# A change to a kernel

A Trainium2 kernel in raw Bass. Each change is traced through the code before it is run; then its result is given, and at the end why.

## The inputs

From the reference program:

~~~python
D_MODEL = 1024
BATCH = 1
SEQ = 2048
DEPTH = 1
DEC_BATCH = 8
DEC_SEQ = 1
PAST_LEN = 2048
PAGE_SIZE = 128
HEAD_DIM = 64
N_HEADS = 8
D_ATT = N_HEADS * HEAD_DIM
D_CONV = D_MODEL - D_ATT
D_MIX = D_ATT + D_CONV
DILATED_CFGS = ((128, 1), (512, 4), (2048, 16))
WIN_MAX = max(w for w, _ in DILATED_CFGS)
ATT_BLK = 128
CONV_W = 31
NUM_BUCKETS = 32
MAX_DISTANCE = WIN_MAX
N_GROUPS = 4
EXPERTS_PER_GROUP = 8
N_EXPERTS = N_GROUPS * EXPERTS_PER_GROUP
TOP_K = 2
D_EXPERT = 512
EXPERT_BLK = 128
EPS = 1e-6
NEG_INF = -1e30
D_IN = 3 * D_ATT + 2 * D_CONV
kernel_name = 'hybrid_dilated_attn_conformer_conv_hmoe_step'
_drawn_inputs = setup_inputs
def setup_inputs(seed: int = 0) -> dict:
    key = jax.random.key(seed)
    ks = jax.random.split(key, 26)
    nrm = lambda k, s, sc: jax.random.normal(k, s, jnp.float32) * sc
    D = D_MODEL
    return {
        'x_prompt': nrm(ks[0], (BATCH, SEQ, D), 1.0),
        'x_sample': nrm(ks[1], (DEC_BATCH, DEC_SEQ, D), 1.0),
        'cache_k': nrm(ks[2], (DEPTH, DEC_BATCH, WIN_MAX, N_HEADS, HEAD_DIM), 1.0),
        'cache_v': nrm(ks[3], (DEPTH, DEC_BATCH, WIN_MAX, N_HEADS, HEAD_DIM), 1.0),
        'state_conv': nrm(ks[4], (DEPTH, DEC_BATCH, CONV_W - 1, D_CONV), 0.5),
        'c_prompt': nrm(ks[5], (BATCH, D), 1.0),
        'c_sample': nrm(ks[6], (DEC_BATCH, D), 1.0),
        'rel_bias': nrm(ks[7], (NUM_BUCKETS, N_HEADS), 0.1),
        'w_ada': nrm(ks[8], (DEPTH, D, 6 * D), 0.5 * D ** -0.5),
        'b_ada': nrm(ks[9], (DEPTH, 6 * D), 0.01),
        'g_norm1': 1.0 + nrm(ks[10], (DEPTH, D), 0.01),
        'w_in': nrm(ks[11], (DEPTH, D, D_IN), D ** -0.5),
        'conv_w': nrm(ks[12], (DEPTH, CONV_W, D_CONV), CONV_W ** -0.5),
        'conv_b': nrm(ks[13], (DEPTH, D_CONV), 0.01),
        'ln_g': 1.0 + nrm(ks[14], (DEPTH, D_CONV), 0.01),
        'ln_b': nrm(ks[15], (DEPTH, D_CONV), 0.01),
        'w_out': nrm(ks[16], (DEPTH, D_MIX, D), D_MIX ** -0.5),
        'g_norm2': 1.0 + nrm(ks[17], (DEPTH, D), 0.01),
        'w_router_group': nrm(ks[18], (DEPTH, D, N_GROUPS), D ** -0.5),
        'b_router_group': nrm(ks[19], (DEPTH, N_GROUPS), 0.01),
        'w_router_expert': nrm(ks[20], (DEPTH, D, N_EXPERTS), D ** -0.5),
        'b_router_expert': nrm(ks[21], (DEPTH, N_EXPERTS), 0.01),
        'w_expert_gate': nrm(ks[22], (DEPTH, N_EXPERTS, D, D_EXPERT), D ** -0.5),
        'w_expert_up': nrm(ks[23], (DEPTH, N_EXPERTS, D, D_EXPERT), D ** -0.5),
        'w_expert_down': nrm(ks[24], (DEPTH, N_EXPERTS, D_EXPERT, D), D_EXPERT ** -0.5),
        'g_final': 1.0 + nrm(ks[25], (D,), 0.01),
    }
def setup_inputs(seed=0):
    import zlib
    import numpy as np
    out = dict(_drawn_inputs(seed))
    spreads = {}
    factors = {'rel_bias': 8.0,
     'b_ada': 3.798,
     'g_norm1': 5.799,
     'conv_b': 8.0,
     'ln_g': 8.0,
     'ln_b': 8.0,
     'g_norm2': 7.69,
     'b_router_group': 8.0,
     'b_router_expert': 15.304,
     'g_final': 32.063}
    for name, (base, spread) in spreads.items():
        noise = np.random.default_rng([zlib.crc32(name.encode()), seed]).standard_normal(out[name].shape)
        drawn = base * np.exp(spread * noise) if base else spread * noise
        out[name] = jnp.asarray(drawn.astype(out[name].dtype))
    for name, factor in factors.items():
        out[name] = (out[name] * factor).astype(out[name].dtype)
    return out
~~~

## The kernel

This version passes the check below. Parts that the changes do not touch are left out, as marked.

~~~python
from contextlib import ExitStack
import math
import numpy as np
import concourse.bass as bass
import concourse.mybir as mybir
from concourse.alu_op_type import AluOpType as ALU
F32 = mybir.dt.float32
F32R = mybir.dt.float32r
I32 = mybir.dt.int32
U32 = mybir.dt.uint32
ACT = mybir.ActivationFunctionType
AX = mybir.AxisListType
ds = bass.ds
P = 128
SEQ = 2048
DEC = 8
D = 1024
KD = D // P
HEADS = 8
DH = 64
DATT = HEADS * DH
DCONV = D - DATT
KC = DCONV // P
DIN = 3 * DATT + 2 * DCONV
TAPS = 31
# ... lines 26 to 28 left out
BUCKETS = 32
GROUPS = 4
PER = 8
NEXP = GROUPS * PER
DEXP = 512
KF = DEXP // P
# ... lines 35 to 38 left out
ROWS = SEQ + DEC
CAP = (ROWS + P - 1) // P * P
MAXBLK = NEXP + (2 * ROWS) // P + 1
VEC = 384
NUMW = DATT + 2 * HEADS
def t5_bucket(dist):
    n = np.maximum(np.asarray(dist), 0)
    half = BUCKETS // 2
# ... lines 47 to 49 left out
def constant_columns():
# ... lines 51 to 73 left out
    parts["lower"] = np.tile((np.arange(NEXP)[None, :] < np.arange(NEXP)[:, None]).reshape(1, -1), (P, 1))
# ... lines 75 to 86 left out
    at, cols = {}, []
    n = 0
    for name, a in parts.items():
        at[name] = (n, a.shape[1])
        cols.append(np.asarray(a, np.float32))
        n += a.shape[1]
    return at, np.ascontiguousarray(np.concatenate(cols, axis=1))
def decoder_step(nc, t, const_at, stop_after=99):
    with ExitStack() as whole:
        def persistent(name, shape, dt=F32):
            return whole.enter_context(nc.sbuf_tensor(name, shape, dt))
        K = persistent("K", [P, t["constants"].shape[1]])
        def const(name, rows=P):
            n, w = const_at[name]
            return K[0:rows, n:n + w]
# ... lines 102 to 143 left out
    def sem(name):
        mine.append(nc.alloc_semaphore(name))
        return mine[-1]
# ... lines 147 to 151 left out
def setup_and_modulation(nc, t, dr, const, K, state, WIN_SB):
    NCH = 6 * D // 512
    with ExitStack() as ctx:
        def sb(name, shape, dt=F32):
            return ctx.enter_context(nc.sbuf_tensor(name, shape, dt))
        def ps(name, shape):
            return ctx.enter_context(nc.psum_tensor(name, shape, F32))
        sem = stage_semaphores(nc, ctx)
        CN = sb("CN", [P, D])
# ... lines 161 to 167 left out
        VE = sb("VE", [HEADS, 3 * VEC])
        Z = sb("Z", [P, NEXP * CAP // P], I32)
        TP = ps("TP0", [P, KD, P])
        MP = ps("MP0", [P, 2, 512])
        BP = ps("BP0", [P, 4, 512])
# ... lines 173 to 181 left out
        with nc.Block() as block:
# ... lines 183 to 228 left out
            def _(dve):
# ... lines 230 to 234 left out
                for b in range(3):
                    last = nc.vector.tensor_copy(VE[:, b * VEC:(b + 1) * VEC], BP[0:HEADS, b, 0:VEC])
# ... lines 237 to 244 left out
            def _(pe):
                pe.wait_ge(consts_in, 16)
                pe.wait_ge(silu_ready, 1)
                for k in range(KD):
                    last = nc.tensor.transpose(TP[:, k], CN[:, k * P:(k + 1) * P], const("ident"))
# ... lines 250 to 265 left out
def input_projection(nc, t, dr, const, WIN_SB):
    with ExitStack() as ctx:
        def sb(name, shape, dt=F32):
            return ctx.enter_context(nc.sbuf_tensor(name, shape, dt))
        def ps(name, shape):
            return ctx.enter_context(nc.psum_tensor(name, shape, F32))
        sem = stage_semaphores(nc, ctx)
# ... lines 273 to 277 left out
        CW, TAPW = sb("CW", [TAPS + 1, DCONV]), sb("TAPW", [P, KC, TAPS + 1])
        GEXT = sb("GEXT", [P, KC, TAPS - 1 + P])
        CONV = sb("CONV", [P, KC, P])
        TP = ps("TP1", [P, KD, P])
        PJ = ps("PJ", [P, 5, 512])
        GT = ps("GT", [P, KC, P])
        mods_in, gain_ready, taps_in = sem("mods_in"), sem("gain_ready"), sem("taps_in")
        taps_psum, taps_ready, ext_zero = sem("taps_psum"), sem("taps_ready"), sem("ext_zero")
        x_in, ssq_ready, ms_ready, rstd_ready = sem("x_in"), sem("ssq_ready"), sem("ms_ready"), sem("rstd_ready")
# ... lines 287 to 297 left out
        with nc.Block() as block:
            @block.sync
            def _(sp):
                for n, which in enumerate((1, 0)):
                    dst = (GAIN, SHIFT)[n]
# ... lines 303 to 436 left out
            def _(pe):
                pe.wait_ge(taps_in, 32)
                for c in range(KC):
                    last = nc.tensor.transpose(GT[:, c, 0:TAPS + 1], CW[:, c * P:(c + 1) * P], const("ident")[0:TAPS + 1, 0:TAPS + 1])
# ... lines 441 to 446 left out
                        mm = nc.tensor.transpose(TP[:, k], H[:, k * P:(k + 1) * P], const("ident"))
# ... lines 448 to 458 left out
                        mm = nc.tensor.transpose(GT[:, c], GLU[:, c * P:(c + 1) * P], const("ident"))
# ... lines 460 to 474 left out
def prompt_attention(nc, t, dr, const):
# ... lines 476 to 486 left out
    HH = HEADS // 2
    branch = [s[1] for s in segments for _ in range(s[2])]
    width = [s[0] for s in segments for _ in range(s[2])]
    shape = [(branch[g], width[g - 1] if g else 0, width[g], width[g + 1] if g + 1 < BLOCKS else 0) for g in range(BLOCKS)]
# ... lines 491 to 505 left out
    with ExitStack() as ctx:
        def sb(name, shape, dt=F32):
            return ctx.enter_context(nc.sbuf_tensor(name, shape, dt))
        def ps(name, shape):
            return ctx.enter_context(nc.psum_tensor(name, shape, F32))
        sem = stage_semaphores(nc, ctx)
# ... lines 512 to 532 left out
        with nc.Block() as block:
            @block.sync
            def _(sp):
# ... lines 536 to 539 left out
                def load(g, seg, j):
                    nk, b, _, r, n = seg
                    n1 = n(j)
                    own, first = (n1 * P, (n1 - nk + 1) * P) if isinstance(n1, int) else (sp.snap(n1 * P), sp.snap((n1 - nk + 1) * P))
# ... lines 544 to 563 left out
            def _(pool):
# ... lines 565 to 575 left out
                def store(g, seg, j):
                    nk, b, _, r, n = seg
                    n1 = n(j)
                    first = pool.snap(n1 * P) if not isinstance(n1, int) else n1 * P
# ... lines 580 to 587 left out
                for n, seg in enumerate(segments):
                    last = seg[2] - 1 if n == len(segments) - 1 else seg[2]
# ... lines 590 to 635 left out
            def _(act):
                def take_probs(g, nk):
                    for u in range(2):
                        act.wait_ge(p_turned, g * 4 + (u + 1) * 2 // nk)
                        nc.scalar.copy(PTS[:, u], TB[u][:]).then_inc(first_pt, 1)
# ... lines 641 to 653 left out
                def take_rows(g):
                    act.wait_ge(pv_done, g + 1)
                    wait(act, o_out, g * 16)
                    nc.scalar.copy(O[:], OP[:]).then_inc(o_taken, 1)
# ... lines 658 to 667 left out
            def _(pe):
# ... lines 669 to 671 left out
                        mm = nc.tensor.transpose(TQ[:, h], QN[:, h * P:(h + 1) * P], const("ident"))
                    mm.then_inc(q_turned, 1)
                def turn_k(g, nk, u):
                    if u == 0:
                        pe.wait_ge(k_in, g * 16 + 16)
                    for n in range(4):
                        pair, k = u * HH // nk + n // nk, n % nk
                        mm = nc.tensor.transpose(TB[u][:, n], KN[:, k, pair * P:(pair + 1) * P], const("ident"))
# ... lines 680 to 693 left out
                        mm = nc.tensor.transpose(TB[u % 2][:, n], PR[head // HH][:, head % HH, k * P:(k + 1) * P], const("ident"))
                    mm.then_inc(p_turned, 2 // nk)
                def values(g, nk, u):
# ... lines 697 to 700 left out
                    for n in range(4):
                        head, k = u * 4 // nk + n // nk, n % nk
                        cols = slice(head // 2 * P, head // 2 * P + P)
# ... lines 704 to 706 left out
                def round_(g, b, before, nk, behind):
# ... lines 708 to 716 left out
                    for n, u in enumerate(range(max(units - 2, 0), units)):
# ... lines 718 to 731 left out
def decode_mixers(nc, t, dr, const, state):
# ... lines 733 to 735 left out
    with ExitStack() as ctx:
        def sb(name, shape, dt=F32):
            return ctx.enter_context(nc.sbuf_tensor(name, shape, dt))
        def ps(name, shape):
            return ctx.enter_context(nc.psum_tensor(name, shape, F32))
        sem = stage_semaphores(nc, ctx)
        R = sb("DROWS", [DEC, 4, DATT])
# ... lines 743 to 746 left out
        P0, P8 = sb("P0", [BH, 1]), sb("P8", [DEC, HEADS])
        PTD, PB, OM = sb("PTD", [P, 3, BH]), sb("PB", [P, 3, HEADS]), sb("OM", [HEADS, DATT])
        ROW, ATT, A0 = sb("ROW", [1, DATT]), sb("ATT", [DEC, DATT]), sb("A0", [DEC, DATT])
        ST, CWR = sb("ST", [4 * TS, 2, DCONV]), sb("CWR", [4 * TS, DCONV])
        WL, CB, LG, LB = sb("WL", [DEC, DCONV]), sb("CB", [DEC, DCONV]), sb("LGD", [DEC, DCONV]), sb("LBD", [DEC, DCONV])
        CVN, BS, MV, VE, RS, TH = sb("CVN", [DEC, DCONV]), sb("BSD", [DEC, 6]), sb("MVD", [DEC, 2]), sb("VED", [DEC, 1]), sb("RSD", [DEC, 1]), sb("THD", [DEC, DCONV])
        MIX = sb("MIXD", [DEC, D])
        STP, PTP, OD, OR, CP = ps("STP", [BH, 3, P]), ps("PTP", [P, 3, BH]), ps("OD", [HEADS, DATT]), ps("OR", [P, DATT]), ps("CP", [DEC, DCONV])
        rows_in, conv_in, k_in, v_in = sem("rows_in"), sem("conv_in"), sem("dk_in"), sem("dv_in")
        mul_done, red_done, s_turned, s0_done, n0_out, n0_in = sem("mul_done"), sem("red_done"), sem("s_turned"), sem("s0_done"), sem("n0_out"), sem("n0_in")
        step, exp_ready, p0_ready, p0_out, p8_in = sem("softmax_step"), sem("dexp_ready"), sem("p0_ready"), sem("p0_out"), sem("p8_in")
        p_turned, ptd_ready, pb_ready, od_done, om_ready, or_done, row_ready, row_out, att_in = (sem("p_turned"), sem("ptd_ready"), sem("pb_ready"), sem("od_done"),
                                                                                               sem("om_ready"), sem("or_done"), sem("row_ready"), sem("row_out"), sem("att_in"))
        row_free = sem("row_free")
        cstep, conv_sum, var_ready, rs_ready, th_ready, mix_ready, mix_out, state_out = (sem("cstep"), sem("conv_sum"), sem("var_ready"), sem("rs_ready"), sem("th_ready"),
                                                                                        sem("mix_ready"), sem("mix_out"), sem("state_out"))
        with nc.Block() as block:
            @block.sync
            def _(sp):
                sp.dma_start(R[:], dr["dec"].rearrange("n b c -> b n c")).then_inc(rows_in, 16)
                with sp.Fori(0, DEC) as b:
                    sp.wait_ge(red_done, b + 1)
                    sp.dma_start(QB[:], dr["dec"][0, ds(b, 1), :].to_broadcast([P, DATT])).then_inc(k_in, 16)
                    for n, dil in enumerate(DILATIONS):
                        keys = t["cache_k"][ds(b, 1), (WIN - P * dil) * DATT:].rearrange("a (p x) -> (a p) x", p=P)[:, 0:DATT]
                        sp.dma_start(CK[:, n], keys).then_inc(k_in, 16)
                with sp.Fori(0, DEC) as b:
                    sp.wait_ge(od_done, b + 1)
                    for n, dil in enumerate(DILATIONS):
                        vals = t["cache_v"][ds(b, 1), (WIN - P * dil) * DATT:].rearrange("a (p x) -> (a p) x", p=P)[:, 0:DATT]
                        sp.dma_start(CV[:, n], vals).then_inc(v_in, 16)
            @block.gpsimd
            def _(pool):
                pool.dma_start(t["new_conv_sample"][:, 0:(TS - 1) * DCONV], t["state_conv"][:, DCONV:]).then_inc(state_out, 16)
                pool.dma_start(t["new_conv_sample"][:, (TS - 1) * DCONV:], dr["dec"][3]).then_inc(state_out, 16)
                for b in range(4):
                    pool.dma_start(CWR[b * TS:(b + 1) * TS, :], t["conv_w"][0, 0:TS, :]).then_inc(conv_in, 16)
                pool.dma_start(ST[:], t["state_conv"].rearrange("b (w c) -> (b w) c", w=TS).rearrange("(n r) c -> r n c", n=2)).then_inc(conv_in, 16)
                for dst, src in ((WL, t["conv_w"][0, TS:TAPS, :]), (CB, t["conv_b"]), (LG, t["ln_g"]), (LB, t["ln_b"])):
                    pool.dma_start(dst[:], src.to_broadcast([DEC, DCONV])).then_inc(conv_in, 16)
# ... lines 787 to 798 left out
                with pool.Fori(0, DEC) as b:
                    pool.wait_ge(row_ready, b + 1)
                    pool.dma_start(dr["mix"][ds(b, 1), 0:DATT], ROW[:]).then_inc(row_out, 16)
                    pool.wait_ge(row_out, b * 16 + 16)
                    pool.sem_inc(row_free, 1)
                pool.wait_ge(row_out, 16 * DEC)
                pool.dma_start(ATT[:], dr["mix"][:, 0:DATT]).then_inc(att_in, 16)
                pool.wait_ge(mix_ready, 2)
                pool.dma_start(dr["mix"], MIX[:]).then_inc(mix_out, 16)
                pool.wait_ge(mix_out, 16)
                pool.wait_ge(state_out, 32)
            @block.scalar
            def _(act):
                act.wait_ge(cstep, 8)
                nc.scalar.activation(TH[:], CVN[:], ACT.Tanh, scale=0.5).then_inc(th_ready, 1)
                act.wait_ge(step, 4)
                nc.scalar.activation(PE_[:], SS[:], ACT.Exp, bias=NMD[:], scale=1.0, accum_out=LD[:]).then_inc(exp_ready, 1)
            @block.vector
            def _(dve):
                dve.sem_inc(red_done, 1)
                dve.wait_ge(rows_in, 16)
                nc.vector.tensor_tensor(QK0[:], R[:, 0], R[:, 1], ALU.mult).then_inc(mul_done, 1)
                dve.wait_ge(mul_done, 1)
                nc.vector.tensor_reduce(S0[:], QK0[:].rearrange("b (h e) -> b h e", e=DH), AX.X, ALU.add).then_inc(s0_done, 1)
                dve.wait_ge(conv_in, 16 * 9)
                nc.vector.tensor_tensor(ST[:], ST[:], CWR[:, None, :].to_broadcast([4 * TS, 2, DCONV]), ALU.mult).then_inc(cstep, 1)
# ... lines 825 to 835 left out
                nc.vector.tensor_scalar(CVN[:], CVN[:], MV[:, 0:1], RS[:], ALU.subtract, ALU.mult).then_inc(cstep, 1)
# ... lines 837 to 842 left out
                with dve.Fori(0, DEC) as b:
                    dve.wait_ge(k_in, b * 64 + 64)
                    nc.vector.tensor_tensor(TMP[:], CK[:], QB[:, None, :].to_broadcast([P, 3, DATT]), ALU.mult).then_inc(mul_done, 1)
                    dve.wait_ge(mul_done, b + 2)
                    nc.vector.tensor_reduce(SC[:, :, ds(b * HEADS, HEADS)], TMP[:].rearrange("p n (h e) -> p n h e", e=DH), AX.X, ALU.add).then_inc(red_done, 1)
# ... lines 848 to 864 left out
                with dve.Fori(0, DEC) as b:
                    dve.wait_ge(od_done, b + 1)
                    nc.vector.tensor_copy(PB[:], PTD[:, :, ds(b * HEADS, HEADS)]).then_inc(pb_ready, 1)
# ... lines 868 to 874 left out
                nc.vector.tensor_tensor(A0[:].rearrange("b (h e) -> b h e", e=DH), R[:, 2].rearrange("b (h e) -> b h e", e=DH),
                                        P8[:, :, None].to_broadcast([DEC, HEADS, DH]), ALU.mult).then_inc(step, 1)
# ... lines 877 to 879 left out
            def _(pe):
                pe.sem_inc(od_done, 1)
                pe.sem_inc(row_free, 1)
# ... lines 883 to 888 left out
                    mm = nc.tensor.transpose(STP[:, n], SC[:, n], const("ident"))
# ... lines 890 to 892 left out
                    mm = nc.tensor.transpose(PTP[:, n], SS[:, n * P:(n + 1) * P], const("ident")[0:BH, 0:BH])
# ... lines 894 to 902 left out
def output_projection_and_routing(nc, t, dr, const, state):
# ... lines 904 to 910 left out
    def there(tile, last=TILES):
# ... lines 912 to 919 left out
    with ExitStack() as ctx:
        def sb(name, shape, dt=F32):
            return ctx.enter_context(nc.sbuf_tensor(name, shape, dt))
        def ps(name, shape):
            return ctx.enter_context(nc.psum_tensor(name, shape, F32))
        sem = stage_semaphores(nc, ctx)
# ... lines 926 to 931 left out
        BS, MV, VE, RS, Y, TH = sb("BS3", [P, 6]), sb("MV3", [P, 2]), sb("VE3", [P, 1]), sb("RS3", [P, 1]), sb("Y3", [P, DCONV]), sb("TH3", [P, DCONV])
# ... lines 933 to 944 left out
        weights_in, mods_in, gain_ready, preset = sem("w3_in"), sem("mods3_in"), sem("gain3_ready"), sem("preset")
        br_in, cc_in, x_in = sem("br_in"), sem("cc_in"), sem("x3_in")
# ... lines 947 to 957 left out
        with nc.Block() as block:
            @block.sync
            def _(sp):
                for n, (dst, part) in enumerate(((GATE, 2), (GAIN, 4), (SHIFT, 3))):
                    sp.dma_start(dst[:, 0], dr["mod"][DEC:DEC + 1, part * D:(part + 1) * D].to_broadcast([P, D])).then_inc(mods_in, 16)
                    sp.dma_start(dst[0:DEC, 1], dr["mod"][0:DEC, part * D:(part + 1) * D]).then_inc(mods_in, 16)
                sp.dma_start(G2[:], t["g_norm2"].to_broadcast([P, D])).then_inc(mods_in, 16)
                sp.dma_start(LNG[:], t["ln_g"].to_broadcast([P, DCONV])).then_inc(mods_in, 16)
                sp.dma_start(LNB[:], t["ln_b"].to_broadcast([P, DCONV])).then_inc(mods_in, 16)
                sp.dma_start(BR[:, 0:GROUPS], t["b_router_group"].to_broadcast([P, GROUPS])).then_inc(mods_in, 16)
                sp.dma_start(BR[:, GROUPS:], t["b_router_expert"].to_broadcast([P, NEXP])).then_inc(mods_in, 16)
                def load(i, row):
                    if not isinstance(i, int):
                        sp.sem_inc(loading, 1)
                    sp.dma_start(NB[:], dr["num"].rearrange("b s c -> s b c")[ds(row, P)]).then_inc(br_in, 16)
                    sp.dma_start(ST[:], dr["stat"].rearrange("b s c -> s b c")[ds(row, P)]).then_inc(br_in, 16)
                    sp.dma_start(CC[:], dr["conv"].rearrange("(c p) s -> p c s", p=P)[:, :, ds(row, P)]).then_inc(cc_in, 16)
                def round_(i):
# ... lines 976 to 985 left out
                    if there(i):
                        n = rows_of(i)
                        src = t["x_sample"][:, 0] if n == DEC else t["x_prompt"][0, ds(row, P)]
# ... lines 989 to 1091 left out
            def _(dve):
# ... lines 1093 to 1138 left out
                def route(i):
                    at = [0]
                    def step(ins):
                        at[0] += 1
                        ins.then_inc(rstep, 1)
                        dve.wait_ge(rstep, i * RST + at[0])
# ... lines 1145 to 1156 left out
                    nc.vector.tensor_tensor(DV[:], V8[:, 1:2], V8[:, 0:1], ALU.subtract).then_inc(gap_ready, 1)
                    step(nc.vector.max_index(I8[:], V8[:], L8[:]))
                    assert at[0] == RST
                def choose(i):
                    nc.vector.tensor_copy(I2[:], I8[:, 0:2]).then_inc(cstep, 1)
                    dve.wait_ge(cstep, i * 5 + 1)
                    stt(EID[:], GF[:].to_broadcast([P, 2]), float(PER), I2[:], ALU.mult, ALU.add).then_inc(cstep, 1)
                    dve.wait_ge(cstep, i * 5 + 2)
                    nc.vector.tensor_tensor(OH[:], const("iota")[:, None, :].to_broadcast([P, 2, NEXP]), EID[:, :, None].to_broadcast([P, 2, NEXP]), ALU.is_equal).then_inc(cstep, 1)
# ... lines 1166 to 1174 left out
                    nc.vector.tensor_copy(state["weight"][:, ds(i, 1)] if not isinstance(i, int) else state["weight"][:, i:i + 1], W1[:, None, :]).then_inc(w_done, 1)
                    nc.vector.tensor_copy(state["expert"][:, ds(i, 1)] if not isinstance(i, int) else state["expert"][:, i:i + 1], EID[:, None, :]).then_inc(w_done, 1)
                def rank(i, rows):
                    dve.wait_ge(rank_done, i + 1)
                    nc.vector.tensor_tensor(CNT[0:rows], CNT[0:rows], A[0:rows], ALU.add).then_inc(counted, 1)
                    nc.vector.tensor_tensor(RSEL[:], OH[:], RP[:, None, :].to_broadcast([P, 2, NEXP]), ALU.mult).then_inc(kstep, 1)
# ... lines 1181 to 1183 left out
                    nc.vector.tensor_copy(state["rank"][:, ds(i, 1)] if not isinstance(i, int) else state["rank"][:, i:i + 1], R2[:, None, :]).then_inc(kstep, 1)
# ... lines 1185 to 1211 left out
            def _(pe):
# ... lines 1213 to 1217 left out
                        mm = nc.tensor.transpose(CP[:, c], CC[:, c], const("ident"))
# ... lines 1219 to 1226 left out
                        mm = nc.tensor.transpose(TPS[:, k], MIX[:, k * P:(k + 1) * P], const("ident"))
                    mm.then_inc(mix_turned, 1)
                def project(i):
# ... lines 1230 to 1232 left out
                    for n in range(D // 512):
                        for k in range(KD):
                            mm = nc.tensor.matmul(OP[:, n * 512:(n + 1) * 512], MT[:, k], WO[:, k, n * 512:(n + 1) * 512], start=k == 0, stop=k == KD - 1)
                    mm.then_inc(proj_done, 1)
                def logits(i):
                    pe.wait_ge(h2_ready, i + 1)
                    for k in range(KD):
                        mm = nc.tensor.transpose(HPS[:, k], H2[:, k * P:(k + 1) * P], const("ident"))
# ... lines 1241 to 1244 left out
                    for k in range(KD):
                        mm = nc.tensor.matmul(LP[:], H2T[:, k], WR[:, k], start=k == 0, stop=k == KD - 1)
# ... lines 1247 to 1252 left out
                    nc.tensor.matmul(RP[:], const("before", rows), A[0:rows], start=True, stop=False)
# ... lines 1254 to 1271 left out
def experts(nc, t, dr, const, state):
    with ExitStack() as ctx:
        def sb(name, shape, dt=F32):
            return ctx.enter_context(nc.sbuf_tensor(name, shape, dt))
        def ps(name, shape):
            return ctx.enter_context(nc.psum_tensor(name, shape, F32))
# ... lines 1278 to 1285 stand in the diff
        LO = [sb(f"LO{n}", [P, KD * DEXP], F32R) for n in range(3)]
        HALF = KD * DEXP // 2
# ... lines 1288 to 1297 stand in the diff
        step, table_ready = sem("table_step"), sem("table_ready")
        def tables(dve):
            at = [0]
            def then(ins):
                at[0] += 1
                ins.then_inc(step, 1)
                dve.wait_ge(step, at[0])
            then(nc.vector.tensor_tensor(CMP[:], state["count"][:, :, None].to_broadcast([P, NEXP, 16]),
                                         const("thresholds")[:, None, :].to_broadcast([P, NEXP, 16]), ALU.is_gt))
            then(nc.vector.tensor_reduce(NBLK[:], CMP[:], AX.X, ALU.add))
            then(nc.vector.tensor_scalar(NBLK[:], NBLK[:], 1.0, None, ALU.add))
            then(nc.vector.tensor_tensor(LOW[:], const("lower").rearrange("p (a b) -> p a b", b=NEXP), NBLK[:, None, :].to_broadcast([P, NEXP, NEXP]), ALU.mult))
            then(nc.vector.tensor_reduce(START[:], LOW[:], AX.X, ALU.add))
            then(nc.vector.tensor_tensor(END[:], START[:], NBLK[:], ALU.add))
            then(nc.vector.tensor_copy(table[:, 0:NEXP], START[:]))
            nc.vector.tensor_copy(table[:, NEXP:], END[:]).then_inc(table_ready, 1)
            dve.wait_ge(table_ready, 1)
        def destinations(dve):
            at = [7]
            def then(ins):
                at[0] += 1
                ins.then_inc(step, 1)
                dve.wait_ge(step, at[0])
            expert = state["expert"][:].rearrange("p t n -> p (t n)")
            then(nc.vector.tensor_tensor(SEL[:], const("iota")[:, None, :].to_broadcast([P, ALLT * 2, NEXP]),
                                         expert[:, :, None].to_broadcast([P, ALLT * 2, NEXP]), ALU.is_equal))
            then(nc.vector.tensor_tensor(SEL[:], SEL[:], START[:, None, :].to_broadcast([P, ALLT * 2, NEXP]), ALU.mult))
            then(nc.vector.tensor_reduce(BASE[:], SEL[:], AX.X, ALU.add))
            then(nc.vector.scalar_tensor_tensor(out=state["dest"][:].rearrange("p t n -> p (t n)"), in0=BASE[:], scalar=float(P),
                                                in1=state["rank"][:].rearrange("p t n -> p (t n)"), op0=ALU.mult, op1=ALU.add))
        def bounds(engine, e):
            first = engine.value_load(table[0:1, ds(e, 1)], min_val=0, max_val=MAXBLK)
            end = engine.value_load(table[0:1, ds(e + NEXP, 1)], min_val=1, max_val=MAXBLK)
            return first, end
        def first_and_last(engine, e):
            first, end = bounds(engine, e)
            return first, engine.snap(end - 1)
        raw = [w[:].rearrange("p k n -> p (k n)") for w in (W1, W3, W2)]
        come = (w1_in, w3_in, w2_in)
        with nc.Block() as block:
            @block.sync
            def _(sp):
# ... lines 1340 to 1352 stand in the diff
                    pool.wait_ge(x_turned, b + 1)
                    pool.sem_inc(fetching, 1)
                    pool.indirect_dma_start(XG[:], None, dr["h2"], bass.IndirectOffsetOnAxis(ap=IDX[:].bitcast(U32), axis=0)).then_inc(x_in, 16)
                pool.wait_ge(table_ready, 1)
                with pool.Fori(0, NEXP) as e:
                    first, end = bounds(pool, e)
                    with pool.Fori(first, end) as b:
                        slot = nc.s_assert_within(pool.snap(e * CAP + (b - first) * P), 0, NEXP * CAP - P,
                                                  skip_runtime_bounds_check_because="an expert's blocks stay inside its CAP slots")
                        pool.dma_start(IDX[:], dr["slot"][ds(slot, P), :]).then_inc(idx_in, 16)
                        pool.wait_ge(idx_in, b * 16 + 16)
                        gather(b)
                        pool.wait_ge(x_in, b * 16 + 16)
                blocks = pool.value_load(table[0:1, 2 * NEXP - 1:2 * NEXP], min_val=1, max_val=MAXBLK)
                gather(blocks)
# ... lines 1368 to 1406 stand in the diff
                    with act.If(last > first):
                        with act.Fori(first, last) as b:
                            block_(b, lambda n: None)
                    block_(last, lambda n: upper(n, e + 1))
# ... lines 1411 to 1500 stand in the diff
            return ctx.enter_context(nc.sbuf_tensor(name, shape, dt))
        sem = stage_semaphores(nc, ctx)
        GATE, GF = sb("GATE6", [P, 2, D]), sb("GF6", [P, D])
# ... lines 1504 to 1507 left out
        x_in, y1_in, y2_in, out_out = ([sem(f"{n}6_{p}") for p in range(2)] for n in ("x_in", "y1_in", "y2_in", "out_out"))
# ... lines 1509 to 1512 left out
        def weight(tile, n, rows):
            return state["weight"][0:rows, ds(tile, 1), n:n + 1].rearrange("p a n -> p (a n)")
        with nc.Block() as block:
            @block.sync
            def _(sp):
                for p in range(2):
                    sp.dma_start(X[:, p], dr["x2"][p * P:(p + 1) * P]).then_inc(x_in[p], 16)
                sp.dma_start(GATE[:, 0], dr["mod"][DEC:DEC + 1, 5 * D:].to_broadcast([P, D])).then_inc(mods_in, 16)
                sp.dma_start(GATE[0:DEC, 1], dr["mod"][0:DEC, 5 * D:]).then_inc(mods_in, 16)
                sp.dma_start(GF[:], t["g_final"].to_broadcast([P, D])).then_inc(mods_in, 16)
                with sp.Fori(0, PAIRS - 1) as i:
                    for p in range(2):
                        row, ahead = sp.snap((i * 2 + p) * P), sp.snap((i * 2 + p + 2) * P)
                        sp.wait_ge(sum_ready, i * 2 + p + 1)
                        sp.dma_start(X[:, p], dr["x2"][ds(ahead, P)]).then_inc(x_in[p], 16)
                        sp.wait_ge(out_ready, i * 2 + p + 3)
                        sp.dma_start(t["y_prompt"][ds(row, P)], OUT[:, p]).then_inc(out_out[p], 16)
                sp.wait_ge(sum_ready, TILES - 1)
                sp.dma_start(X[0:DEC, 0], dr["x2"][SEQ:]).then_inc(x_in[0], 16)
# ... lines 1532 to 1539 left out
            def _(pool):
                def fetch(p, tile, rows):
                    pool.tensor_copy(DST[:, p], state["dest"][:, ds(tile, 1)].rearrange("p a n -> p (a n)")).then_inc(dst_ready, 1)
                    pool.wait_ge(dst_ready, tile + 1)
                    pool.sem_inc(fetching, 1)
                    for n, (y, come) in enumerate(((Y1, y1_in), (Y2, y2_in))):
                        pool.indirect_dma_start(y[0:rows, p], None, dr["y"], bass.IndirectOffsetOnAxis(ap=DST[0:rows, p, n:n + 1], axis=0)).then_inc(come[p], 16)
# ... lines 1547 to 1563 left out
            def _(act):
                for p in range(2):
                    act.sem_inc(out_out[p], 16)
                def first(i, p, tile, rows):
# ... lines 1568 to 1586 left out
            def _(dve):
                dve.sem_inc(out_ready, 2)
                def add(i, p, tile, rows, which):
# ... lines 1590 to 1596 left out
                    dve.wait_ge(x_in[p], i * 16 + 16)
# ... lines 1598 to 1634 left out
    for name, shape in OUTPUTS.items():
# ... lines 1636 to 1646 left out
~~~

## The check

Each version is built for the chip and then run in the instruction-level simulator with its race detector on. The run must end, and the outputs must be finite and agree with the reference within bounds. A version can fail by a data race, a semaphore race, a deadlock, NaN or inf, wrong values, a read of memory that it has not written, or a refusal by the build. The simulator fills memory that was never written with NaN and refuses most reads of bytes that still belong to an earlier tile. The race detector takes semaphore waits and drains, with what follows from them, as order. Queue order serves between TensorE's matmuls and transposes, except in the row-tile case below; on another engine it does not order a compute instruction's write after an earlier compute instruction's read, whatever the distance. It also counts as data races, when nothing orders them, two engines on one PSUM bank and 32-partition quadrant, reads included; two matmuls from different row tiles of one tiling mode into one bank and quadrant; and two Pool instructions in which different Q7 cores both read or both write the same 16 partitions, the cores being counted from each operand's start partition. A wait on an engine's compute instruction covers its earlier compute instructions. Most reads of SBUF or PSUM bytes last written under another tensor's name are refused, padding included.

## Change 1, to the kernel above

~~~diff
--- before.py
+++ after.py
@@ -1278,8 +1278,6 @@
         sem = stage_semaphores(nc, ctx)
         W1, W3, W2 = sb("W1E", [P, KD, DEXP]), sb("W3E", [P, KD, DEXP]), sb("W2E", [P, KF, D])
         fetching = sem("fetching")
-        NOROWS = sb("NOROWS", [P, D])
-        norows_set, norows_out = sem("norows_set"), sem("norows_out")
         IDX, XG, XH, XL = sb("IDX", [P, 1], I32), sb("XG", [P, D]), sb("XH", [P, KD, P], F32R), sb("XL", [P, KD, P], F32R)
         S, G, GH, GL, Y = sb("SE", [P, DEXP]), sb("GE5", [P, DEXP]), sb("GH", [P, KF, P], F32R), sb("GL", [P, KF, P], F32R), sb("YE", [P, D])
         HI = [sb(f"HI{n}", [P, KD * DEXP], F32R) for n in range(3)]
@@ -1288,10 +1286,11 @@
         hi_ready, lo_ready = ([sem(f"{x}_ready{n}") for n in range(3)] for x in ("hi", "lo"))
         xh_ready, gh_ready = sem("xh_ready"), sem("gh_ready")
         XP, AP_, BP, GP, YP = ps("XP", [P, KD, P]), ps("AE", [P, DEXP]), ps("BE5", [P, DEXP]), ps("GP", [P, KF, P]), ps("YP", [P, D])
-        w1_in, w3_in, w2_in, idx_in, x_in = sem("gate_w_in"), sem("up_w_in"), sem("down_w_in"), sem("idx_in"), sem("xg_in")
-        x_turned, xt_ready, a_done, b_done, s_ready, g_ready, g_turned, gt_ready, y_done, y_right, y_left, y_out = (
-            sem("x_turned"), sem("xt_ready"), sem("a_done"), sem("b_done"), sem("s_ready"), sem("g_ready"), sem("g_turned"), sem("gt_ready"), sem("y_done"),
-            sem("y_right"), sem("y_left"), sem("yrows_out"))
+        w1_in, w3_in, w2_in = ([sem(f"{x}_w_in{half}") for half in range(2)] for x in ("gate", "up", "down"))
+        idx_in, x_in = sem("idx_in"), sem("xg_in")
+        x_turned, xl_ready, a_done, b_done, s_ready, g_ready, g_turned, gl_ready, y_done, y_taken, y_out = (
+            sem("x_turned"), sem("xl_ready"), sem("a_done"), sem("b_done"), sem("s_ready"), sem("g_ready"), sem("g_turned"), sem("gl_ready"), sem("y_done"),
+            sem("y_taken"), sem("yrows_out"))
         table = state["blocks"]
         CMP, NBLK, LOW, START, END = sb("CMP", [P, NEXP, 16]), sb("NBLK", [P, NEXP]), sb("LOW", [P, NEXP, NEXP]), sb("START", [P, NEXP]), sb("END", [P, NEXP])
         SEL, BASE = sb("SEL", [P, ALLT * 2, NEXP]), sb("BASE", [P, ALLT * 2])
@@ -1340,13 +1339,18 @@
                 w1, w3 = (t[n][0].rearrange("e (k p) f -> e p k f", p=P) for n in ("w_expert_gate", "w_expert_up"))
                 w2 = t["w_expert_down"][0].rearrange("e (k p) d -> e p k d", p=P)
                 weights = ((W1, w1, w1_in), (W3, w3, w3_in), (W2, w2, w2_in))
+                def half_of(ap, half):
+                    k = ap.shape[1] // 2
+                    return ap[:, half * k:half * k + k]
                 for dst, src, come in weights:
-                    sp.dma_start(dst[:], src[0]).then_inc(come, 16)
+                    for half in range(2):
+                        sp.dma_start(half_of(dst[:], half), half_of(src[0], half)).then_inc(come[half], 16)
                 with sp.Fori(1, NEXP) as e:
                     split = sp.snap(e * 2)
                     for n, (dst, src, come) in enumerate(weights):
-                        sp.wait_ge(lo_ready[n], split)
-                        sp.dma_start(dst[:], src[ds(e, 1)].rearrange("a p k f -> (a p) k f")).then_inc(come, 16)
+                        for half in range(2):
+                            sp.wait_ge(lo_ready[n], sp.snap(split - 1) if half == 0 else split)
+                            sp.dma_start(half_of(dst[:], half), half_of(src[ds(e, 1)].rearrange("a p k f -> (a p) k f"), half)).then_inc(come[half], 16)
             @block.gpsimd
             def _(pool):
                 def gather(b):
@@ -1368,39 +1372,38 @@
             @block.scalar
             def _(act):
                 act.sem_inc(y_out, 16)
-                act.sem_inc(y_left, 1)
+                act.sem_inc(y_taken, 2)
+                act.sem_inc(gh_ready, 2)
                 act.wait_ge(table_ready, 1)
                 blocks = act.value_load(table[0:1, 2 * NEXP - 1:2 * NEXP], min_val=1, max_val=MAXBLK)
                 def take_x(b):
                     act.wait_ge(x_turned, b + 2)
                     nc.scalar.copy(XH[:], XP[:]).then_inc(xh_ready, 1)
                 def upper(n, e):
-                    act.wait_ge(come[n], e * 16 + 16)
                     for half in range(2):
+                        act.wait_ge(come[n][half], e * 16 + 16)
                         cols = slice(half * HALF, half * HALF + HALF)
                         nc.scalar.copy(HI[n][:, cols], raw[n][:, cols]).then_inc(hi_ready[n], 1)
-                for n in range(3):
-                    upper(n, 0)
+                upper(0, 0)
                 take_x(0)
-                act.wait_ge(norows_set, 1)
-                with act.Fori(blocks, MAXBLK) as b:
-                    act.dma_start(dr["y"][ds(act.snap(b * P), P)], NOROWS[:]).then_inc(norows_out, 16)
+                upper(1, 0)
+                upper(2, 0)
                 def block_(b, split):
                     row = act.snap(b * P)
                     act.wait_ge(a_done, b + 2)
                     nc.scalar.activation(S[:], AP_[:], ACT.Silu).then_inc(s_ready, 1)
                     split(0)
-                    act.wait_ge(g_turned, b + 1)
-                    nc.scalar.copy(GH[:], GP[:]).then_inc(gh_ready, 1)
+                    for half in range(2):
+                        act.wait_ge(g_turned, b * 2 + half + 3)
+                        nc.scalar.copy(GH[:, half * 2:half * 2 + 2], GP[:, half * 2:half * 2 + 2]).then_inc(gh_ready, 1)
                     take_x(b + 1)
                     split(1)
-                    act.wait_ge(y_done, b + 2)
                     act.wait_ge(y_out, b * 16 + 16)
-                    nc.scalar.copy(Y[:, 0:D // 2], YP[:, 0:D // 2]).then_inc(y_left, 1)
-                    act.wait_ge(y_left, b + 2)
-                    act.wait_ge(y_right, b + 2)
+                    for half in range(2):
+                        act.wait_ge(y_done, b * 2 + half + 3)
+                        nc.scalar.copy(Y[:, half * 512:half * 512 + 512], YP[:, half * 512:half * 512 + 512]).then_inc(y_taken, 1)
+                    act.wait_ge(y_taken, b * 2 + 4)
                     act.dma_start(dr["y"][ds(row, P)], Y[:]).then_inc(y_out, 16)
-                    act.sem_inc(norows_out, 16)
                     split(2)
                 with act.Fori(0, NEXP - 1) as e:
                     first, last = first_and_last(act, e)
@@ -1411,90 +1414,106 @@
                 first, end = bounds(act, NEXP - 1)
                 with act.Fori(first, end) as b:
                     block_(b, lambda n: None)
-                act.wait_ge(norows_out, MAXBLK * 16)
                 act.wait_ge(y_out, blocks * 16 + 16)
-                act.sem_inc(y_left, 1)
+                act.sem_inc(y_taken, 1)
             @block.vector
             def _(dve):
-                dve.sem_inc(y_right, 1)
-                nc.vector.memset(NOROWS[:], 0.0).then_inc(norows_set, 1)
                 tables(dve)
-                destinations(dve)
-                def lower(n, e, halves=(0, 1)):
-                    for half in halves:
+                def lower(n, e):
+                    for half in range(2):
                         dve.wait_ge(hi_ready[n], e * 2 + half + 1)
                         cols = slice(half * HALF, half * HALF + HALF)
                         nc.vector.tensor_tensor(LO[n][:, cols], raw[n][:, cols], HI[n][:, cols], ALU.subtract).then_inc(lo_ready[n], 1)
                 def rest_x(b):
                     dve.wait_ge(xh_ready, b + 1)
-                    nc.vector.tensor_tensor(XL[:], XP[:], XH[:], ALU.subtract).then_inc(xt_ready, 1)
+                    nc.vector.tensor_tensor(XL[:], XP[:], XH[:], ALU.subtract).then_inc(xl_ready, 1)
                 def block_(b, split):
-                    split(0, (0,))
                     dve.wait_ge(s_ready, b + 1)
                     dve.wait_ge(b_done, b + 2)
-                    nc.vector.tensor_tensor(G[:], S[:], BP[:], ALU.mult).then_inc(g_ready, 1)
-                    dve.wait_ge(gh_ready, b + 1)
-                    nc.vector.tensor_tensor(GL[:], GP[:], GH[:], ALU.subtract).then_inc(gt_ready, 1)
+                    for half in range(2):
+                        cols = slice(half * 256, half * 256 + 256)
+                        nc.vector.tensor_tensor(G[:, cols], S[:, cols], BP[:, cols], ALU.mult).then_inc(g_ready, 1)
+                    for half in range(2):
+                        pair = slice(half * 2, half * 2 + 2)
+                        dve.wait_ge(gh_ready, b * 2 + half + 3)
+                        nc.vector.tensor_tensor(GL[:, pair], GP[:, pair], GH[:, pair], ALU.subtract).then_inc(gl_ready, 1)
                     rest_x(b + 1)
-                    split(0, (1,))
-                    split(1, (0, 1))
-                    dve.wait_ge(y_done, b + 2)
-                    dve.wait_ge(y_out, b * 16 + 16)
-                    nc.vector.tensor_copy(Y[:, D // 2:], YP[:, D // 2:]).then_inc(y_right, 1)
-                    split(2, (0, 1))
-                for n in range(3):
-                    lower(n, 0)
+                    for n in range(3):
+                        split(n)
+                lower(0, 0)
                 rest_x(0)
+                lower(1, 0)
+                lower(2, 0)
+                destinations(dve)
                 with dve.Fori(0, NEXP - 1) as e:
                     first, last = first_and_last(dve, e)
                     with dve.If(last > first):
                         with dve.Fori(first, last) as b:
-                            block_(b, lambda n, halves: None)
-                    block_(last, lambda n, halves: lower(n, e + 1, halves))
+                            block_(b, lambda n: None)
+                    block_(last, lambda n: lower(n, e + 1))
                 first, end = bounds(dve, NEXP - 1)
                 with dve.Fori(first, end) as b:
-                    block_(b, lambda n, halves: None)
+                    block_(b, lambda n: None)
             @block.tensor
             def _(pe):
-                for s in (x_turned, a_done, b_done, y_done):
-                    pe.sem_inc(s, 1)
-                def turn_x(b):
-                    pe.wait_ge(x_in, b * 16 + 16)
+                for s, n in ((x_turned, 1), (a_done, 1), (b_done, 1), (g_turned, 2), (y_done, 2)):
+                    pe.sem_inc(s, n)
+                def turn_x(ks):
+                    for k in ks:
+                        mm = nc.tensor.transpose(XP[:, k], XG[:, k * P:(k + 1) * P], const("ident"))
+                    return mm
+                def turn_g(half):
+                    for k in (half * 2, half * 2 + 1):
+                        mm = nc.tensor.transpose(GP[:, k], G[:, k * P:(k + 1) * P], const("ident"))
+                    mm.then_inc(g_turned, 1)
+                def into_hidden(out, x, w, n, first=False, last=False):
                     for k in range(KD):
-                        mm = nc.tensor.transpose(XP[:, k], XG[:, k * P:(k + 1) * P], const("ident"))
-                    mm.then_inc(x_turned, 1)
+                        mm = nc.tensor.matmul(out, x[:, k], w[n][:, k * DEXP:(k + 1) * DEXP], start=first and k == 0, stop=last and k == KD - 1)
+                    return mm
+                def into_rows(half, g, w, ks, first=False, last=False):
+                    for k in ks:
+                        mm = nc.tensor.matmul(YP[:, half * 512:half * 512 + 512], g[:, k], w[2][:, k * D + half * 512:k * D + half * 512 + 512],
+                                              start=first and k == ks[0], stop=last and k == ks[-1])
+                    return mm
                 pe.wait_ge(table_ready, 1)
-                def products(out, x, k, n, cols, first, last):
-                    hi, lo = x
-                    for at, (a, w) in enumerate(((hi, HI[n]), (lo, HI[n]), (hi, LO[n]))):
-                        mm = nc.tensor.matmul(out, a[:, k], w[:, cols], start=first and at == 0, stop=last and at == 2)
-                    return mm
-                turn_x(0)
+                pe.wait_ge(x_in, 16)
+                turn_x(range(KD)).then_inc(x_turned, 1)
                 with pe.Fori(0, NEXP) as e:
                     first, end = bounds(pe, e)
                     with pe.Fori(first, end) as b:
+                        pe.wait_ge(hi_ready[0], e * 2 + 2)
+                        pe.wait_ge(xh_ready, b + 1)
+                        into_hidden(AP_[:], XH, HI, 0, first=True)
+                        pe.wait_ge(xl_ready, b + 1)
+                        into_hidden(AP_[:], XL, HI, 0)
                         pe.wait_ge(lo_ready[0], e * 2 + 2)
-                        pe.wait_ge(xt_ready, b + 1)
-                        for k in range(KD):
-                            mm = products(AP_[:], (XH, XL), k, 0, slice(k * DEXP, (k + 1) * DEXP), k == 0, k == KD - 1)
-                        mm.then_inc(a_done, 1)
+                        into_hidden(AP_[:], XH, LO, 0, last=True).then_inc(a_done, 1)
+                        pe.wait_ge(hi_ready[1], e * 2 + 2)
+                        into_hidden(BP[:], XH, HI, 1, first=True)
+                        into_hidden(BP[:], XL, HI, 1)
                         pe.wait_ge(lo_ready[1], e * 2 + 2)
-                        for k in range(KD):
-                            mm = products(BP[:], (XH, XL), k, 1, slice(k * DEXP, (k + 1) * DEXP), k == 0, k == KD - 1)
-                        mm.then_inc(b_done, 1)
-                        turn_x(b + 1)
-                        pe.wait_ge(g_ready, b + 1)
-                        for k in range(KF):
-                            mm = nc.tensor.transpose(GP[:, k], G[:, k * P:(k + 1) * P], const("ident"))
-                        mm.then_inc(g_turned, 1)
+                        into_hidden(BP[:], XH, LO, 1, last=True).then_inc(b_done, 1)
+                        pe.wait_ge(x_in, b * 16 + 32)
+                        turn_x(range(6))
+                        pe.wait_ge(g_ready, b * 2 + 1)
+                        turn_g(0)
+                        turn_x(range(6, KD)).then_inc(x_turned, 1)
+                        pe.wait_ge(g_ready, b * 2 + 2)
+                        turn_g(1)
+                        pe.wait_ge(hi_ready[2], e * 2 + 2)
+                        pe.wait_ge(y_taken, b * 2 + 2)
+                        pe.wait_ge(gh_ready, b * 2 + 3)
+                        into_rows(0, GH, HI, (0, 1), first=True)
+                        into_rows(1, GH, HI, (0, 1), first=True)
+                        pe.wait_ge(gh_ready, b * 2 + 4)
+                        into_rows(0, GH, HI, (2, 3))
+                        into_rows(1, GH, HI, (2, 3))
+                        pe.wait_ge(gl_ready, b * 2 + 2)
+                        for half in range(2):
+                            into_rows(half, GL, HI, range(KF))
                         pe.wait_ge(lo_ready[2], e * 2 + 2)
-                        pe.wait_ge(gt_ready, b + 1)
-                        pe.wait_ge(y_right, b + 1)
-                        pe.wait_ge(y_left, b + 1)
-                        for n in range(D // 512):
-                            for k in range(KF):
-                                mm = products(YP[:, n * 512:(n + 1) * 512], (GH, GL), k, 2, slice(k * D + n * 512, k * D + n * 512 + 512), k == 0, k == KF - 1)
-                        mm.then_inc(y_done, 1)
+                        for half in range(2):
+                            into_rows(half, GH, LO, range(KF), last=True).then_inc(y_done, 1)
 def combine_and_normalise(nc, t, dr, const, state):
     with ExitStack() as ctx:
         def sb(name, shape, dt=F32):
~~~

### Trace

1. The diff, hunk by hunk.
 - Declarations: `NOROWS`, `norows_set` and `norows_out` go. The weight semaphores become pairs per half. `xt_ready`, `gt_ready`, `y_right` and `y_left` give way to `xl_ready`, `gl_ready` and `y_taken`.
 - Sync: each weight load becomes two half loads, each with its own semaphore; the first half waits on `split - 1`.
 - Scalar: the zero fill of unused `dr["y"]` blocks goes; `GH` is copied from `GP` in two halves; all of `YP` is now taken by this engine in two halves.
 - Vector: the product `G`, and `GL`, come in two halves; `destinations` moves after the first `lower` and `rest_x` calls; the `YP` copy goes.
 - Tensor: products are regrouped by operand; `turn_g(0)`, two remaining x transposes and `turn_g(1)` are interleaved; `y_done` and `g_turned` count two per block and start at 2.

2. PSUM layout, from the printed shapes. `XP` is 8×128 fp32 = 4096 bytes, two banks. `AE` and `BE5` are 2048 bytes, one bank each. `GP` is `[P, KF, P]` with KF = 512/128 = 4, so 4×128×4 = 2048 bytes, one bank. `YP` is 1024 fp32, two banks. The sum is seven of eight banks. Each size is a whole number of banks, so `GP[:, 0:2]` and `GP[:, 2:4]` are the two halves of one bank, while the two 512-column halves of `YP` are different banks.

3. Weight loads. At e = 1, sync waits for `lo_ready` 1 for half 0 and 2 for half 1. `lower(n, 0)` increments once per half in order, each after `hi_ready` of that half. The value 1 therefore means both readers of raw half 0 have finished. For `W1` and `W3` half_of takes k 0..3, which is columns 0..2047 = `HALF`; for `W2` it takes k 0..1, which is 2×1024 = 2048 columns. The halves match `raw[n][:, cols]`. Each half semaphore has one load in flight, and `upper` waits `e * 16 + 16` on it. This closes.

4. x path. Block 0: `turn_x(range(KD))` brings `x_turned` to 2, `take_x(0)` waits for 2 and sets `xh_ready` 1, and `rest_x(0)` sets `xl_ready` 1. PE waits for both before the next `turn_x`, so the rewrite of `XP` at block b follows ACT's and DVE's reads. In block b the `x_turned` increment sits on the last x transpose, giving b + 3, and `take_x(b + 1)` waits for b + 3. Do the x transposes collide with a reader? No: both readers of the old contents were waited for, and readers of the new contents wait for the last transpose.

5. The `GP` path, block 0, in order on each engine.
 - DVE issues the two `G` halves, setting `g_ready` 1, then 2. There is no wait between them.
 - PE: `pe.wait_ge(g_ready, b * 2 + 1)`, then `turn_g(0)` writes `GP[:, 0:2]` and brings `g_turned` to 3. Then `turn_x(range(6, KD))`, `pe.wait_ge(g_ready, b * 2 + 2)`, and `turn_g(1)` writes `GP[:, 2:4]`, bringing `g_turned` to 4.
 - ACT: `act.wait_ge(g_turned, b * 2 + half + 3)` passes at 3 for half 0, and `nc.scalar.copy(GH[:, half * 2:half * 2 + 2], GP[:, half * 2:half * 2 + 2])` reads the first half of the bank.
 Is ACT's read ordered against `turn_g(1)`? The copy announces its completion through `gh_ready` 3. PE's first wait for that value, `pe.wait_ge(gh_ready, b * 2 + 3)`, comes after `turn_g(1)`. The wait in front of `turn_g(1)` is on `g_ready` 2, from a DVE product that depends on `s_ready`, `b_done` and the preceding DVE work, and on no ACT copy of this block's `GP`. The other direction does not hold either: ACT waited only for 3, while `turn_g(1)` provides 4. The PE write and the ACT read are therefore unordered.

6. Do disjoint columns excuse it? The transposes write all 128 output partitions and the copy reads all 128, so every quadrant is shared, in one bank. The Trainium skill's PSUM page states that two engines on the same bank and quadrant at once collide even at disjoint columns. The check counts this pair as a data race. The overlap is also likely in time: after `turn_g(0)` PE has only two x transposes before `turn_g(1)`, since DVE produces the second `G` half without waiting.

7. A second pair in the same bank. DVE waits `gh_ready` 3 and reads `GP[:, 0:2]` for `GL`. ACT, having finished half 0, reads `GP[:, 2:4]` once `g_turned` is 4. DVE does not wait for ACT's half 1 before its first subtraction, and ACT waits for nothing from `GL`. That is two engines reading one bank with no order, which the check also counts. DVE's first subtraction is likewise unordered with `turn_g(1)`: `gh_ready` 3 follows only `turn_g(0)`.

8. The same question for `YP`. ACT takes half 0 at `y_done` 3 while PE writes half 1, but by step 2 these are different banks. Before the next write PE waits `y_taken` b*2 + 2: at block 0 the initial 2, at block 1 the value 4 after both copies. ACT waits for `y_taken` b*2 + 4 before the store and `y_out` before rewriting `Y`. This closes.

9. `AP_` and `BP`. Rewriting `AP_` in block b + 1 waits `xh_ready` b + 2, issued by ACT after its Silu. Rewriting `BP` follows the `xl_ready` b + 2 wait, issued by DVE after both products. `G` is overwritten by DVE only after the next `b_done`, behind PE's transposes of the previous block. `GL` is protected the same way. These close.

10. HI and LO. `upper(0, e + 1)` follows `a_done` of the last block. `upper(1, e + 1)` follows `take_x`, whose `x_turned` comes after the BP products. `upper(2, e + 1)` follows the final `y_done`. Each LO rewrite waits on the matching `hi_ready`. No cycle appears: PE needs only values produced from its earlier outputs, and the initial 2 on `gh_ready`, `g_turned` and `y_taken` matches the +3 and +4 offsets.

11. Moved `destinations`: `at = [7]` agrees with the seven `then` calls in `tables`, so the `step` counts hold.

12. Removed zero fill. `NBLK` adds one block per expert, and each block below the last `END` is stored whole by ACT. A gather by `dest` names rows inside those blocks, so the removed rows are not named by a valid index. Whether the simulator checks the whole gather source cannot be settled from the printed lines, but that gather runs in a later stage than the `GP` pairs.

13. Weighing: the split of `GP` into halves puts PE, ACT and DVE on one bank with no ordering, from block 0 on and in every later block. No other semaphore or value fault was found ahead of it. The forecast is a data race on the `GP` bank, first between `turn_g(1)` and ACT's copy of `GP[:, 0:2]`, with the ACT and DVE reads as a second case.

Verdict before the run: it fails with a data race (chance of passing: 4 in 100).

### Result

The version failed with a data race.

~~~text
PsumBankConflict: PSUM bank conflict (core 0): Activation READ(GP) and the earlier PE WRITE(GP) both use PSUM bank 4, partitions 0-31, and nothing orders them: the earlier instruction is PE instruction #3955 and engine Activation is only synchronized with PE instructions through #3951.
Prior Instruction I-5277 :  PE Matmult out=[dt.float32@GP_set+384:[[512, 128], [1, 128]]] in=[dt.float32@K_set:[[4613, 128], [1, 128]], dt.float32@GE5_set+384:[[512, 128], [1, 128]]] start_tensor_calc=True stop_tensor_calc=True is_transpose=True tile_size=(128, 128) tile_position=(0, 0)  update:S[g_turned]++1
Current Instruction I-4796 : ACT TensorCopy wait:S[g_turned]>=R[Activation_tmp_4793] out=[dt.float32r@GH_set:[[512, 128], [1, 256]]] in=[dt.float32@GP_set:[[512, 128], [1, 256]]]  update:S[gh_ready]++1
~~~

## Trying a fix

Step 5: PE #3955 is the k = 3 transpose of `turn_g(1)`; ACT's `GP[:, 0:2]` copy is synchronized only through #3951, the k = 1 transpose. Both use bank 4. Each half needs its own bank, which also mends step 7's pairs and keeps the interleaving.

~~~diff
--- before.py
+++ after.py
@@ -1286,5 +1286,5 @@
         hi_ready, lo_ready = ([sem(f"{x}_ready{n}") for n in range(3)] for x in ("hi", "lo"))
         xh_ready, gh_ready = sem("xh_ready"), sem("gh_ready")
-        XP, AP_, BP, GP, YP = ps("XP", [P, KD, P]), ps("AE", [P, DEXP]), ps("BE5", [P, DEXP]), ps("GP", [P, KF, P]), ps("YP", [P, D])
+        XP, AP_, BP, GP, YP = ps("XP", [P, KD, P]), ps("AE", [P, DEXP]), ps("BE5", [P, DEXP]), ps("GP", [P, 2 * KF, P]), ps("YP", [P, D])
         w1_in, w3_in, w2_in = ([sem(f"{x}_w_in{half}") for half in range(2)] for x in ("gate", "up", "down"))
         idx_in, x_in = sem("idx_in"), sem("xg_in")
@@ -1396,5 +1396,5 @@
                     for half in range(2):
                         act.wait_ge(g_turned, b * 2 + half + 3)
-                        nc.scalar.copy(GH[:, half * 2:half * 2 + 2], GP[:, half * 2:half * 2 + 2]).then_inc(gh_ready, 1)
+                        nc.scalar.copy(GH[:, half * 2:half * 2 + 2], GP[:, half * KF:half * KF + 2]).then_inc(gh_ready, 1)
                     take_x(b + 1)
                     split(1)
@@ -1437,5 +1437,5 @@
                         pair = slice(half * 2, half * 2 + 2)
                         dve.wait_ge(gh_ready, b * 2 + half + 3)
-                        nc.vector.tensor_tensor(GL[:, pair], GP[:, pair], GH[:, pair], ALU.subtract).then_inc(gl_ready, 1)
+                        nc.vector.tensor_tensor(GL[:, pair], GP[:, half * KF:half * KF + 2], GH[:, pair], ALU.subtract).then_inc(gl_ready, 1)
                     rest_x(b + 1)
                     for n in range(3):
@@ -1465,5 +1465,5 @@
                 def turn_g(half):
                     for k in (half * 2, half * 2 + 1):
-                        mm = nc.tensor.transpose(GP[:, k], G[:, k * P:(k + 1) * P], const("ident"))
+                        mm = nc.tensor.transpose(GP[:, half * 2 + k], G[:, k * P:(k + 1) * P], const("ident"))
                     mm.then_inc(g_turned, 1)
                 def into_hidden(out, x, w, n, first=False, last=False):
~~~

The halves now start at indices 0 and 4, in separate banks. Within each bank the order is PE write, ACT copy, DVE subtraction through `g_turned` and `gh_ready`; `gl_ready` holds back the next write. PSUM grows from seven to exactly eight banks, as in the setup stage. No semaphore count changes. The main remaining risk is a fault hidden so far, such as the removed zero fill of `dr["y"]`. A pass is likely. Chance of passing: 83 in 100.

The patched version passed the check.

The run confirms that a bank for each half removes the conflict, with every count unchanged and the zero fill still gone; the patched version was not run on a chip. This cures the fault: the overlap of PE, ACT and DVE on different halves stays. It gives up the eighth PSUM bank and leaves half of each `GP` bank unused. The try says that each half needs its own bank; an order between the accesses would also satisfy the rule, and separate banks are needed only to keep that overlap.

## Why change 1 failed

The rule is in the stated check and the Trainium skill's PSUM page: two engines on one bank and 32-partition quadrant need an order, even at disjoint columns.

In the kernel before change 1, one `g_turned` increment followed all four transposes, and DVE waited for ACT's single whole copy. By that page, an overlap on a chip raises `PSUM_COLLISION` and can corrupt the read; that timing was not run.

The trace in hindsight. Step 5 decided it, naming the exact pair. Step 6 supplied the disjoint-column rule.

Step 10 is false in "PE needs only values produced from its earlier outputs". PE also waits on `x_in` from Pool's gather, and its first `hi_ready[0]` value, 2, comes from `upper(0, 0)` after weight loads. There is no cycle all the same: the patched run ended.

Step 7's further pairs on the one `GP` bank are not in the message of the failing run; the patched version lacks them, since the halves lie in separate banks.

Step 12's doubt about the gather source is settled for this check: the patched version passed without the zero fill.

To carry over. When one semaphore for a whole PSUM tile is split into per-half signals so that a reader starts sooner, check whether both halves lie in one bank and 32-partition quadrant: the writer's next half and a reader on another engine, and readers on two engines, then need an order, or separate banks or quadrants.
